# A change to a kernel

A Trainium2 kernel in raw Bass. Each change is traced through the code before it is run; then its result is given, and at the end why.

## The inputs

From the reference program:

~~~python
D_MODEL = 1024
BATCH = 1
SEQ = 256
DEPTH = 2
CHUNK = 64
PLE_DIM = 256
EPS = 1e-6
N_EVEN = (DEPTH + 1) // 2
N_ODD = DEPTH // 2
MIX_WIDTH = D_MODEL
A_HEADS = 8
A_HEAD_DIM = MIX_WIDTH // 2 // A_HEADS
A_WIDTH = A_HEADS * A_HEAD_DIM
GMLP_BLOCK = 128
B_WIDTH = MIX_WIDTH - A_WIDTH
CONV_W = 3
AB_IN = 2 * A_WIDTH + 3 * B_WIDTH
C_HEAD_DIM = 128
C_HEADS = D_MODEL // C_HEAD_DIM
C_WIDTH = C_HEADS * C_HEAD_DIM
D_FF = ((8 * D_MODEL // 3 + 127) // 128) * 128
N_EXPERTS = 8
TOP_K = 2
E_FF = 7 * D_MODEL // 2
kernel_name = "hybrid_gmlp_shortconv_hgrn2_moe_trunk"
_drawn_inputs = setup_inputs
def setup_inputs(seed: int = 0) -> dict:
    key = jax.random.key(seed)
    ks = iter(jax.random.split(key, 32))
    f32 = jnp.float32
    def nrm(shape, scale):
        return jax.random.normal(next(ks), shape, f32) * scale
    return {
        "x": nrm((BATCH, SEQ, D_MODEL), 1.0),
        "p": nrm((DEPTH, BATCH, SEQ, PLE_DIM), 1.0),
        "norm_g": 1.0 + nrm((DEPTH, 4, D_MODEL), 0.1),
        "w_in_ab": nrm((N_EVEN, D_MODEL, AB_IN), D_MODEL ** -0.5),
        "a_ln_g": 1.0 + nrm((N_EVEN, A_WIDTH), 0.1),
        "a_ln_b": nrm((N_EVEN, A_WIDTH), 0.1),
        "a_ws": nrm((N_EVEN, A_HEADS, GMLP_BLOCK, GMLP_BLOCK), GMLP_BLOCK ** -0.5),
        "a_bs": 1.0 + nrm((N_EVEN, A_HEADS, GMLP_BLOCK), 0.1),
        "b_conv": nrm((N_EVEN, CONV_W, B_WIDTH), CONV_W ** -0.5),
        "w_out_ab": nrm((N_EVEN, MIX_WIDTH, D_MODEL), MIX_WIDTH ** -0.5),
        "ffn_w_gu": nrm((N_EVEN, D_MODEL, 2 * D_FF), D_MODEL ** -0.5),
        "ffn_w_down": nrm((N_EVEN, D_FF, D_MODEL), D_FF ** -0.5),
        "w_in_c": nrm((N_ODD, D_MODEL, 4 * C_WIDTH), D_MODEL ** -0.5),
        "lb_param": nrm((DEPTH, C_WIDTH), 0.5),
        "c_onorm_g": 1.0 + nrm((N_ODD, C_WIDTH), 0.1),
        "w_out_c": nrm((N_ODD, C_WIDTH, D_MODEL), C_WIDTH ** -0.5),
        "w_router": nrm((N_ODD, D_MODEL, N_EXPERTS), D_MODEL ** -0.5),
        "b_router": nrm((N_ODD, N_EXPERTS), 0.01),
        "e_w_gu": nrm((N_ODD, N_EXPERTS, D_MODEL, 2 * E_FF), D_MODEL ** -0.5),
        "e_w_down": nrm((N_ODD, N_EXPERTS, E_FF, D_MODEL), E_FF ** -0.5),
        "ple_w_proj": nrm((DEPTH, PLE_DIM, D_MODEL), PLE_DIM ** -0.5),
        "ple_w_gate": nrm((DEPTH, D_MODEL, D_MODEL), D_MODEL ** -0.5),
    }
def setup_inputs(seed=0):
    import zlib
    import numpy as np
    out = dict(_drawn_inputs(seed))
    spreads = {}
    factors = {}
    for name, (base, spread) in spreads.items():
        noise = np.random.default_rng([zlib.crc32(name.encode()), seed]).standard_normal(out[name].shape)
        drawn = base * np.exp(spread * noise) if base else spread * noise
        out[name] = __import__('jax').numpy.asarray(drawn.astype(out[name].dtype))
    for name, factor in factors.items():
        out[name] = (out[name] * factor).astype(out[name].dtype)
    return out
~~~

## The kernel

This version passes the check below. Parts that the changes do not touch are left out, as marked.

~~~python
from contextlib import ExitStack
import concourse.bass as bass
from concourse import mybir
ALU = mybir.AluOpType
ACT = mybir.ActivationFunctionType
AXX = mybir.AxisListType.X
F32 = mybir.dt.float32
F32R = mybir.dt.float32r
BF16 = mybir.dt.bfloat16
I32 = mybir.dt.int32
U8 = mybir.dt.uint8
P = 128
RING = 6
RAW = 3
GW = 2048
HW = GW // 2
N = 512
EPS = 1e-6
V_N00, V_N02, V_N10, V_N12, V_LB0, V_LB1, V_ABS, V_CONV, V_COLS = 0, 8, 16, 24, 32, 40, 48, 56, 68
def trunk(nc, x_d, pT_d, columns_d, norm_g, w_in_ab, a_ln_g, a_ln_b, wsT_d, w_out_ab, ffn_w_gu,
          ffn_w_down, w_in_c, c_onorm_g, w_out_c, w_router, b_router, e_w_gu, e_w_down,
          ple_w_proj, ple_w_gate, out_d):
    _, SEQ, D = x_d.shape
    T = SEQ // P
    KT = D // P
    HK = KT // 2
    FF = ffn_w_down.shape[1]
    FB = FF // 256
    E = e_w_down.shape[1]
    EF = e_w_down.shape[2]
    EU = EF // N
    ITEM = 6 * EU
    XTRA = T * P * 2 // (P + 1)
    ITEMS = E + XTRA
# ... lines 35 to 40 left out
    G_PLE0 = G_FFN + 3 * FB
    G_INC = G_PLE0 + 5
    G_OUTC = G_INC + 16
    G_MOE = G_OUTC + 4
    assert G_MOE % RING == 0 and ITEM % RING == 0 and G_MOE % RAW == 0
    with ExitStack() as ctx:
# ... lines 47 to 51 left out
        w_hi = sb("w_hi", [P, RING, GW], F32R)
        w_lo = sb("w_lo", [P, RING, GW], F32R)
        x = sb("x", [P, T, D])
        xn = sb("xn", [P, T, D])
        xT_hi = sb("xT_hi", [P, KT, SEQ], F32R)
        xT_lo = sb("xT_lo", [P, KT, SEQ], F32R)
        gain = sb("gain", [P, D])
        hT_hi = sb("hT_hi", [P, N], F32R)
        hT_lo = sb("hT_lo", [P, N], F32R)
# ... lines 61 to 63 left out
        before = sb("before", [P, P])
        iota_c = sb("iota_c", [P, P])
        seg = sb("seg", [P, 7, P], U8)
        zeros = sb("zeros", [P, N], BF16)
        junk = sb("junk", [P, T * D], BF16)
        vcol = sb("vcol", [P, V_COLS])
        wr_split = sb("wr_split", [P, KT, 2 * E], F32R)
# ... lines 71 to 80 left out
        PS = ctx.enter_context(nc.psum_tensor("PS", [P, 8, N], F32))
        def area(k, n=1):
            return SC[:, 1024 * k:1024 * (k + n)]
        wr = SC[:, 1024:1024 + KT * E].rearrange("p (k e) -> p k e", k=KT)
# ... lines 85 to 98 left out
        pT_split = ((xT_hi[:, HK:KT, P:2 * P], xT_lo[:, HK:KT, P:2 * P]),
                    (xT_hi[:, HK:KT, 0:P], xT_lo[:, HK:KT, 0:P]))
        sg = junk[:, :].bitcast(F32)[:, 0:N]
        hh = junk[:, :].bitcast(F32)[:, N:2 * N]
        pT_in = SC[:, 4 * 1024 + 512:5 * 1024]
        embeds = (area(6, 2).rearrange("p (t c n) -> p t c n", t=T, c=2),
# ... lines 105 to 122 left out
        ybuf = nc.dram_tensor("ybuf", [ROWS + P, D], F32).ap()
        xbuf = nc.dram_tensor("xbuf", [SEQ, D], F32).ap()
        spare = seg[:, :, :].rearrange("p k n -> p (k n)").bitcast(F32)
# ... lines 126 to 132 left out
        ye_hi, ye_lo = xT_hi[:, :, P:2 * P], xT_lo[:, :, P:2 * P]
        sel = SC[:, 4 * 1024:4 * 1024 + T * P].rearrange("p (t c) -> p t c", t=T)
        x_full = [sem(f"x_full{t}") for t in range(T)]
        raw_full = [(sem(f"raw_full{i}a"), sem(f"raw_full{i}b")) for i in range(RING)]
        hi_done, lo_done, used = sem("hi_done"), sem("lo_done"), sem("used")
# ... lines 138 to 142 left out
        xT_psum, xT_act, xT_ready = sem("xT_psum"), sem("xT_act"), sem("xT_ready")
# ... lines 144 to 146 left out
        x_ready, y_half = sem("x_ready"), sem("y_half")
# ... lines 148 to 152 left out
        silu_done, h_ready, cur_step = sem("silu_done"), sem("h_ready"), sem("cur_step")
        hT_psum, hT_act, hT_ready = sem("hT_psum"), sem("hT_act"), sem("hT_ready")
        pT_act, pT_ready = sem("pT_act"), sem("pT_ready")
        gate_act = sem("gate_act")
# ... lines 157 to 174 left out
        stored = sem("stored")
        more_raw = [area(k, 2) for k in (2, 5, 7)]
        def raw_slot(g):
            return g % RAW if g < G_MOE else g % RING
        def raw_part(g, s):
            k = raw_slot(g)
            return raw[:, k, s * HW:(s + 1) * HW] if k < RAW else more_raw[k - RAW][:, s * HW:(s + 1) * HW]
        def raw_count(g, turns):
            if g < G_MOE:
                return turns * (16 * RING // RAW) + 16 * (g // RAW + 1)
            return turns * 16 + 16 * ((g - G_MOE) // RING + 1 + (G_MOE // RAW if g % RING < RAW else 0))
        def tile_bank(t, final):
            return 4 - 3 * t if final else 4 + 2 * t
        embed_banks = ((0, 1, 2, 3), (0, 3, 6, 7))
        Y_OUT, Y_FFN, Y_PLE0, Y_OUTC, Y_MOE, Y_PLE1 = 0, 2, 5, 7, 9, 10
        ROOT = D ** -0.5
        assert ROOT == 2.0 ** -5
        def o_bank(t):
            return 4 + 2 * t
        def level_bank(n):
            return 4 + 2 * (n % 2)
        def x_count(stage, t, c):
            return 2 * (stage * T + t) + c + 1
        def rstd(n, t):
            return ss[:, 6 + t:7 + t] if n == 0 else lbc[:, 2, 2 * (n - 1) + t:2 * (n - 1) + t + 1]
        def y_rstd(t):
            return lbc[:, 2, 6 + t:7 + t]
        block = ctx.enter_context(nc.Block())
        @block.sync
        def _(sp):
            def load(g, src, turns=0, first=False):
                back = RAW if g < G_MOE or first else RING
                for s in range(2):
                    part = slice(s * HW, (s + 1) * HW)
                    if g >= RAW:
                        sp.wait_ge(lo_done, turns * 2 * RING + (2 * (g - back) + s + 1))
                    sp.dma_start(raw_part(g, s), src[:, part]).then_inc(raw_full[raw_slot(g)][s], 16)
            sp.dma_start(x[:, 0, :], x_d[0, 0:P, :]).then_inc(x_full[0], 16)
            sp.dma_start(vcol[:, :], columns_d).then_inc(columns_full, 16)
            g = G_AB
            for c in (1, 2, 3, 4, 0):
                for h in range(2):
                    load(g, w_in_ab[2 * c + h])
                    if g == G_AB + 1:
                        sp.dma_start(x[:, 1, :], x_d[0, P:2 * P, :]).then_inc(x_full[1], 16)
# ... lines 220 to 230 left out
            with sp.Fori(0, (FB - 1) // 2) as it:
# ... lines 232 to 234 left out
            load_down(G_PLE0 - 1, FB - 1)
# ... lines 236 to 252 left out
            def unit_gu(g, e, u, turns, first=False):
                for q in range(4):
                    if first and q == RAW:
                        sp.wait_ge(o_ready, T)
                    src = e_w_gu[bass.ds(e, 1), bass.ds(u * 4 + q, 1), :, :]
                    load(g + q, src.rearrange("e g p n -> p (e g n)"), turns, first and q < RAW)
            def unit_down(g, e, u, turns):
                for j in range(2):
                    src = dn[bass.ds(e, 1), bass.ds(u * (N * D) + j * 256 * D, 256 * D)]
                    load(g + j, src.rearrange("e (p m) -> p (e m)", p=P), turns)
            def load_item(i, e, following):
                with sp.Fori(0, EU - 1) as u:
                    unit_gu(G_MOE + 4, e, u + 1, i * EU + u)
                    unit_down(G_MOE + 8, e, u, i * EU + u)
                if following is not None:
                    unit_gu(G_MOE + ITEM - 2, following, 0, i * EU)
                    unit_down(G_MOE + ITEM + 2, e, EU - 1, i * EU)
                else:
                    unit_down(G_MOE + ITEM - 2, e, EU - 1, i * EU)
                    load_proj(1, G_MOE + ITEM, i * EU)
            unit_gu(G_MOE, 0, 0, 0, True)
            sp.wait_ge(x_ready, x_count(3, T - 1, 1))
            with sp.Fori(0, E - 1) as i:
                load_item(i, i, i + 1)
            sp.wait_ge(table_ready, 1)
            last_item = sp.value_load(itab[0:1, 0:1], min_val=E - 1, max_val=ITEMS - 1)
            with sp.If(last_item > E - 1):
                with sp.Fori(E - 1, last_item) as i:
                    e = sp.value_load(itab[0:1, bass.ds(i - (E - 2), 1)], min_val=0, max_val=E - 1)
                    following = sp.value_load(itab[0:1, bass.ds(i - (E - 3), 1)], min_val=0, max_val=E - 1)
                    load_item(i, e, following)
# ... lines 284 to 295 stand in the diff
            def step(ins):
                count[0] += 1
                ins.then_inc(pool_step, 1)
                pool.wait_ge(pool_step, count[0])
            step(pool.memset(ident[:, :], 0.0))
            step(pool.affine_select(out=ident[:, :], in_=ident[:, :], compare_op=ALU.not_equal, fill=1.0, base=0,
                                    pattern=[[-1, P]], channel_multiplier=1))
            step(pool.memset(ones[:, :], 1.0))
            step(pool.affine_select(out=before[:, :], in_=ones[:, :], compare_op=ALU.is_gt, fill=0.0, base=0,
                                    pattern=[[1, P]], channel_multiplier=-1))
            pool.memset(zeros[:, :], 0.0).then_inc(consts, 1)
            pool.iota(iota_c[:, :].bitcast(I32), pattern=[[1, P]], base=0, channel_multiplier=0).then_inc(seg_in, 1)
            pool.iota(rt[:, 0:P].bitcast(I32), pattern=[[0, P]], base=0, channel_multiplier=1).then_inc(seg_in, 1)
            pool.wait_ge(lo_done, 2)
            pool.dma_start(wr[:, :, :], w_router).then_inc(router_full, 16)
            pool.dma_start(br[:, :], b_router[0:1, :].broadcast_to([P, E])).then_inc(router_full, 16)
            pool.dma_start(wsT, wsT_d).then_inc(ws_full, 16)
# ... lines 313 to 315 left out
            for n, v in enumerate(gains):
                if n:
                    pool.wait_ge(gain_free, n)
                pool.dma_start(gain[:, :], v.broadcast_to([P, D])).then_inc(gain_full, 16)
                if n == 2:
                    pool.dma_start(ybuf[0:ROWS, :].rearrange("(p a) (b c) -> p (a b) c", p=P, c=N // 2),
                                   zeros[:, :].bitcast(F32).unsqueeze(1).broadcast_to(
                                       [P, ROWS // P * D // (N // 2), N // 2])).then_inc(rows_zero, 16)
# ... lines 324 to 327 left out
            pool.wait_ge(x_ready, x_count(3, T - 1, 1))
# ... lines 329 to 334 left out
            last_item = pool.value_load(itab[0:1, 0:1], min_val=E - 1, max_val=ITEMS - 1)
# ... lines 336 to 341 left out
            with pool.Fori(0, last_item) as i:
# ... lines 343 to 347 left out
            write_rows(last_item)
            pool.wait_ge(rows_written, last_item * 16 + 16)
            pool.wait_ge(gat_done, last_item * 2 + 2)
# ... lines 351 to 354 left out
        def _(pe):
            def split_matmul(out, a_hi, a_lo, b_hi, b_lo, start, stop):
                pe.matmul(out, a_hi, b_hi, start=start, stop=False, skip_group_check=True)
                pe.matmul(out, a_lo, b_hi, start=False, stop=False, skip_group_check=True)
                return pe.matmul(out, a_hi, b_lo, start=False, stop=stop, skip_group_check=True)
            banks_of = ((0, 1), (2, 3), (4, 5), (6, 7), (4, 6), (5, 7), (4, 1), (5, 2))
            OUT, OUT_FINAL = 4, 6
            def part(g, s, t, pair, h, first, last):
                for j in (2 * s, 2 * s + 1):
                    r = slice(j * N, (j + 1) * N)
                    tok = slice(t * P, (t + 1) * P)
                    m = split_matmul(PS[:, banks_of[pair][t], :], xT_hi[:, HK * h + j, tok], xT_lo[:, HK * h + j, tok],
                                     w_hi[:, g % RING, r], w_lo[:, g % RING, r],
                                     first and j == 0, last and j == HK - 1)
                return m
            def half_granule(g, pair, h, first, last, turns=0):
                for s in range(2):
                    pe.wait_ge(lo_done, turns * 2 * RING + (2 * g + s + 1))
                    for t in range(T):
                        m = part(g, s, t, pair, h, first, last)
                    m.then_inc(used, 1)
            def seg(g, pair, h, t, first, last, ready=None, closing=False, turns=0):
                if ready is not None:
                    pe.wait_ge(xT_ready, 2 * (ready + t) + h + 1)
                for s in range(2):
                    if t == 0:
                        pe.wait_ge(lo_done, turns * 2 * RING + (2 * g + s + 1))
                    m = part(g, s, t, pair, h, first, last)
                    if t == T - 1:
                        m.then_inc(used, 1)
                if closing and t == 0:
                    m.then_inc(y_half, 1)
                return m
            def tile_by_tile(granules, ready, turn=(), closing=False, turns=0):
                for t in range(T):
                    for g, pair, h, first, last in granules:
                        if g == granules[-1][0] and t < len(turn):
                            turn[t]()
                        seg(g, pair, h, t, first, last, ready, closing and last, turns)
            def turn_half(src, t, b, final=False):
                for j in range(HK):
                    kt = HK * b + j
                    m = pe.transpose(PS[:, tile_bank(t, final) + b, j * P:(j + 1) * P], src[:, t, kt * P:(kt + 1) * P],
                                     ident[:, :])
                m.then_inc(xT_psum, 1)
            def turn_x(stage, t, final=False):
                for b in range(2):
                    pe.wait_ge(x_ready, x_count(stage, t, b))
# ... lines 403 to 414 left out
            for t in range(T):
                for k in range(4):
                    if t == 0 and k == 2:
                        load_turn(1)
                    seg(G_AB + k, k // 2, k % 2, t, k % 2 == 0, k % 2 == 1, 0)
# ... lines 420 to 446 left out
            seg(G_OUT, OUT, 1, 0, True, False)
# ... lines 448 to 453 left out
            seg(G_OUT + 1, OUT + 1, 1, 0, True, False)
            seg(G_OUT, OUT, 1, 1, True, False)
            pe.wait_ge(yaT_ready, 1)
            seg(G_OUT + 2, OUT, 0, 0, False, True, closing=True)
            seg(G_OUT + 3, OUT + 1, 0, 0, False, True, closing=True)
            seg(G_OUT + 1, OUT + 1, 1, 1, True, False)
            seg(G_OUT + 2, OUT, 0, 1, False, True)
            turn_x(0, 0)
            seg(G_OUT + 3, OUT + 1, 0, 1, False, True)
# ... lines 463 to 473 left out
            def down_part(g, r, c, t, start, stop):
                a = slice((r * T + t) * P, (r * T + t + 1) * P)
                w = slice(r * D + c * N, r * D + (c + 1) * N)
                return split_matmul(PS[:, 4 + 2 * t + c, :], hT_hi[:, a], hT_lo[:, a],
                                    w_hi[:, g % RING, w], w_lo[:, g % RING, w], start, stop)
            def ffn_down(g, n, turns=0, first=False):
                pe.wait_ge(hT_ready, n)
                for r in range(2):
                    pe.wait_ge(lo_done, turns * 2 * RING + (2 * g + r + 1))
# ... lines 483 to 485 left out
                    m.then_inc(used, 1)
            def ffn_last(g, n):
                pe.wait_ge(hT_ready, n)
                pe.wait_ge(lo_done, 2 * g + 2)
                for t in range(T):
                    for c in range(2):
                        for r in range(2):
                            m = down_part(g, r, c, t, False, r == 1)
                            if t == T - 1 and c == 1:
                                m.then_inc(used, 1)
                        if not (t == T - 1 and c == 1):
                            m.then_inc(y_half, 1)
            def gu_seg(k, t):
                seg(G_FFN + k, k // 2, k % 2, t, k % 2 == 0, k % 2 == 1, T)
# ... lines 500 to 512 left out
            with pe.Fori(0, (FB - 3) // 2) as it:
# ... lines 514 to 517 left out
            ffn_last(G_PLE0 - 1, FB)
            def proj_half(layer, g, kk, turns=0, counts=(1, 1)):
                pe.wait_ge(lo_done, turns * 2 * RING + (2 * g + kk + 1))
                for c in range(2):
                    for t in range(T):
                        a_hi, a_lo = (v[:, kk * T + t, :] for v in pT_split[layer])
                        w = slice(kk * D + c * N, kk * D + (c + 1) * N)
                        m = split_matmul(PS[:, embed_banks[layer][2 * c + t], :], a_hi, a_lo,
                                         w_hi[:, g % RING, w], w_lo[:, g % RING, w], kk == 0, kk == 1)
                if counts[kk]:
                    m.then_inc(used, counts[kk])
            def ple_gate(g, stage, xt, following, final, turns=0):
                pair = OUT_FINAL if final else OUT
# ... lines 531 to 542 left out
            def proj_part(n, s):
                h = n % 2
                pe.wait_ge(lo_done, 2 * (G_INC + n) + s + 1)
                for t in range(T):
                    m = part(G_INC + n, s, t, n // 2 % 2, h, h == 0, h == 1)
                m.then_inc(used, 1)
# ... lines 549 to 555 left out
            def level(n):
                pe.wait_ge(qk_ready, n + 1)
                for hd in range(HEADS):
                    for t in range(T):
                        tok = slice(t * P, (t + 1) * P)
                        if n == 0:
                            c = (hd % 2) * SEQ + t * P
                            m = pe.matmul(PS[:, 4 + hd // 2, c:c + P], kT[:, hd, tok], qT[:, hd, tok],
                                          start=True, stop=True, skip_group_check=True)
                        else:
                            w = 2 ** (n - 1)
                            c = (hd % 4 * T + t) * (P // 2)
                            m = pe.matmul(PS[:, level_bank(n) + hd // 4, c:c + P // 2].rearrange("p (m w) -> p m w", w=w),
                                          kT[:, hd, tok],
                                          qT[:, hd, tok].rearrange("p (m e w) -> p m e w", e=2, w=w)[:, :, 1, :],
# ... lines 571 to 622 left out
            seg(G_INC + 14, 1, 0, 0, True, False)
            weigh_values(1)
            seg(G_INC + 15, 1, 1, 0, False, True).then_inc(gate_half, 1)
            seg(G_INC + 14, 1, 0, 1, True, False)
# ... lines 627 to 631 left out
            seg(G_INC + 15, 1, 1, 1, False, True)
# ... lines 633 to 635 left out
            for t in range(T):
                tok = slice(t * P, (t + 1) * P)
# ... lines 638 to 641 left out
                for k in range(KT):
                    if k % HK == 0:
                        pe.wait_ge(xT_ready, 2 * (5 * T + t) + k // HK + 1)
                    o = 2 * E * t
                    pe.matmul(PS[:, 0, o:o + 2 * E], xT_hi[:, k, tok], wr_split[:, k, :],
                              start=(k == 0), stop=False, skip_group_check=True)
                    m = pe.matmul(PS[:, 0, o:o + E], xT_lo[:, k, tok], wr_hi[:, k, :],
                                  start=False, stop=(k == KT - 1), skip_group_check=True)
# ... lines 650 to 667 left out
                    m = pe.transpose(PS[:, 3, t * P:(t + 1) * P], sel[:, t, :], ident[:, :])
                m.then_inc(tsel_psum, 1)
            def turn_src():
                for t in range(T):
                    m = pe.matmul(PS[:, 3, 1:2], sel[:, t, :], token[:, t:t + 1], start=(t == 0), stop=(t == T - 1),
                                  skip_group_check=True)
                m.then_inc(src_psum, 1)
            def turn_xg(n):
                pe.wait_ge(x_rows, n * 16)
                for k in range(KT):
                    m = pe.transpose(PS[:, 6 + k // HK, (k % HK) * P:(k % HK + 1) * P], xg_rows[:, k * P:(k + 1) * P], ident[:, :])
                    if k % HK == HK - 1:
                        m.then_inc(gat_done, 1)
            def turn_rows():
                pe.matmul(PS[:, 3, 0:1], ident[:, :], marks[:, 3:4], start=True, stop=False, skip_group_check=True)
                for t in range(T):
# ... lines 684 to 691 stand in the diff
                        for j in range(HK):
                            if j % 2 == 0:
                                pe.wait_ge(lo_done, turns * 2 * RING + (2 * (g + 2 * side + h) + j // 2 + 1))
                            r = slice(j * N, (j + 1) * N)
                            s = (g + 2 * side + h) % RING
                            m = split_matmul(PS[:, side, :], xT_hi[:, HK * h + j, 0:P], xT_lo[:, HK * h + j, 0:P],
                                             w_hi[:, s, r], w_lo[:, s, r], h == 0 and j == 0, h == 1 and j == HK - 1)
                            if j % 2:
                                m.then_inc(used, 1)
            def unit_turn(n):
                pe.wait_ge(h_ready, n)
                hv = hh.rearrange("p (j q r) -> p j r q", j=2, r=2)
                for j in range(2):
                    for r in range(2):
                        c = (j * 2 + r) * P
                        m = pe.transpose(PS[:, 2, c:c + P], hv[:, j, r, :], ident[:, :])
                m.then_inc(hT_psum, 1)
            def unit_down(g, n, last, turns, first=False):
                pe.wait_ge(hT_ready, n)
                for j in range(2):
                    for r in range(2):
                        pe.wait_ge(lo_done, turns * 2 * RING + (2 * (g + j) + r + 1))
                        for c in range(2):
                            a = slice((j * 2 + r) * P, (j * 2 + r + 1) * P)
                            w = slice(r * D + c * N, r * D + (c + 1) * N)
                            s = (g + j) % RING
                            m = split_matmul(PS[:, 4 + c, :], hT_hi[:, a], hT_lo[:, a],
                                             w_hi[:, s, w], w_lo[:, s, w], first and j == 0 and r == 0,
                                             last and j == 1 and r == 1)
                        m.then_inc(used, 1)
            def last_down(g, n, turns):
                pe.wait_ge(hT_ready, n)
                for j, r, c in ((0, 0, 0), (0, 0, 1), (0, 1, 0), (0, 1, 1), (1, 0, 0), (1, 1, 0), (1, 0, 1), (1, 1, 1)):
                    if c == 0:
                        pe.wait_ge(lo_done, turns * 2 * RING + (2 * (g + j) + r + 1))
                    a = slice((j * 2 + r) * P, (j * 2 + r + 1) * P)
                    w = slice(r * D + c * N, r * D + (c + 1) * N)
                    s = (g + j) % RING
                    m = split_matmul(PS[:, 4 + c, :], hT_hi[:, a], hT_lo[:, a], w_hi[:, s, w], w_lo[:, s, w],
                                     False, j == 1 and r == 1)
                    if c == 1:
                        m.then_inc(used, 1)
# ... lines 734 to 748 stand in the diff
                def unit(u):
                    unit_gu(G_MOE + 4, i * EU + u)
                    unit_down(G_MOE + 8, i * EU + u + (FB + 1), False, i * EU + u)
                    unit_turn(i * EU + u + (FB + 2))
                with pe.Fori(1, EU - 2) as u:
                    unit(u)
                if not last:
                    turn_xg(i + 1)
                unit(EU - 2)
                if last:
                    pe.wait_ge(pT_ready, 2)
                    proj_half(1, G_MOE, 0, i * EU + EU, (0, 2))
                    pe.wait_ge(selT_ready, 1)
                    last_down(G_MOE + ITEM - 2, i * EU + (FB + EU), i * EU)
                else:
                    pe.wait_ge(dst_ready, i + 2)
                    turn_rows()
                    unit_gu(G_MOE + ITEM - 2, i * EU, i * 2 + 4)
                    unit_down(G_MOE + ITEM + 2, i * EU + (FB + EU), True, i * EU)
# ... lines 768 to 770 left out
            gather(0)
            gather(1)
            pe.wait_ge(cur_step, 1)
            turn_rows()
            warm(5)
            unit_gu(G_MOE, 0, 2)
            pe.wait_ge(table_ready, 1)
            last_item = pe.value_load(itab[0:1, 0:1], min_val=E - 1, max_val=ITEMS - 1)
            with pe.Fori(0, last_item) as i:
                item(i, False)
            item(last_item, True)
            for t, c in ((0, 0), (0, 1), (1, 0), (1, 1)):
                if t == 0:
                    pe.wait_ge(ye_ready, c + 1)
                o, q = PS[:, (4, 1)[t] + c, :], slice(HK * c, HK * (c + 1))
                pe.matmul(o, selT[:, t, :], ye_hi[:, q, :], start=True, stop=False, skip_group_check=True)
                pe.matmul(o, selT[:, t, :], ye_lo[:, q, :], start=False, stop=True,
# ... lines 788 to 799 stand in the diff
                for s in range(2):
                    part = slice(s * HW, (s + 1) * HW)
                    if g >= RING:
                        act.wait_ge(used, turns * 2 * RING + (2 * (g - RING) + s + 1))
                    act.wait_ge(raw_full[raw_slot(g)][s], raw_count(g, turns))
                    act.activation(w_hi[:, g % RING, part], raw_part(g, s), ACT.Copy).then_inc(hi_done, 1)
            def product(g, turns=0):
                act.wait_ge(used, turns * 2 * RING + 2 * g)
            def his(a, b):
                for g in range(a, b):
                    hi(g)
            def xT_half(t, n, v, b, final=False):
                act.wait_ge(xT_psum, 2 * T * n + 2 * t + b + 1)
                for j in range(HK):
                    kt, src = HK * b + j, PS[:, tile_bank(t, final) + b, j * P:(j + 1) * P]
                    m = act.activation(xT_hi[:, kt, t * P:(t + 1) * P], src, ACT.Copy,
# ... lines 816 to 820 left out
            def square_y(t, c, src):
                act.activation(junk[:, t * D + c * N:t * D + (c + 1) * N], src, ACT.Square, scale=ROOT,
# ... lines 823 to 825 left out
            def square_x(t):
                act.activation(junk[:, t * D:(t + 1) * D], x[:, t, :], ACT.Square, scale=ROOT,
# ... lines 828 to 847 left out
            product(G_AB + 2)
            by_tile(av, PS[:, 0:2, :], ACT.Gelu_apprx_tanh, 0, v_gelu)
            his(7, 9)
            product(G_AB + 4)
            by_tile(xb, PS[:, 2:4, :], ACT.Copy, 0, xb_ready)
            his(9, 12)
            product(G_AB + 8)
# ... lines 855 to 859 left out
            product(G_AB + 10)
            act.wait_ge(ybT_ready, 1)
            act.activation(xT_hi[:, HK:KT, :], ybT, ACT.Copy).then_inc(yb_act, 1)
            by_tile(uu, PS[:, 0:2, :], ACT.Gelu_apprx_tanh, 0, u_ready)
            act.wait_ge(yT_psum, 1)
            act.activation(xT_hi[:, 0:HK, :], PS[:, 0:2, :].rearrange("p b (k s) -> p (b k) s", k=2),
# ... lines 866 to 872 left out
            for c in range(2):
                product(G_OUT + 3 + c)
# ... lines 875 to 879 left out
            def silu(b):
# ... lines 881 to 883 left out
                m.then_inc(silu_done, 1)
# ... lines 885 to 887 left out
            product(G_FFN + 2)
# ... lines 889 to 892 left out
            product(G_FFN + 4)
# ... lines 894 to 898 left out
            product(G_FFN + 7)
# ... lines 900 to 902 left out
            with act.Fori(0, (FB - 3) // 2) as it:
                for j in range(2):
                    hi(27 + 3 * j, it)
                    hi(28 + 3 * j, it)
                    product(G_FFN + 10 + 3 * j, it)
# ... lines 908 to 913 left out
            def gate(t, c, final=False):
                act.activation(embeds[1 if final else 0][:, t, c, :], PS[:, tile_bank(t, final) + c, :], ACT.Sigmoid).then_inc(gate_act, 1)
            product(G_PLE0 - 2)
# ... lines 917 to 922 left out
            product(G_PLE0)
# ... lines 924 to 926 left out
            product(G_PLE0 + 1)
            xT(1, 2, None)
            his(52, 54)
            for t in range(T):
                if t:
                    his(54, 56)
                for c in range(2):
                    if t == 0:
                        act.wait_ge(y_half, Y_PLE0 + c + 1)
                    else:
                        product(G_PLE0 + 3 + 2 * c)
                    gate(t, c)
                xT(t, 3, V_N10)
                act.wait_ge(x_ready, x_count(2, t, 1))
                square_x(t)
            his(56, 59)
            product(G_INC + 2)
            by_tile(f_nat[:, :, 0:N], PS[:, 0:2, :], ACT.Copy, 2, f_evac)
            his(59, 61)
            product(G_INC + 4)
            by_tile(f_nat[:, :, N:D], PS[:, 2:4, :], ACT.Copy, 2, f_evac)
            his(61, 62)
            product(G_INC + 6)
            by_tile(q_nat[:, :, 0:N], PS[:, 0:2, :], ACT.Copy, 2, q_evac)
            for b in range(4):
                act.wait_ge(fT_psum, b + 1)
                act.activation(fT[:, 2 * b:2 * b + 2, :], PS[:, 4 + b, :].rearrange("p (h s) -> p h s", h=2),
                               ACT.Sigmoid).then_inc(fT_act, 1)
            his(62, 64)
            product(G_INC + 8)
            by_tile(q_nat[:, :, N:D], PS[:, 2:4, :], ACT.Copy, 2, q_evac)
# ... lines 958 to 962 left out
            product(G_INC + 10)
            by_tile(iv[:, :, 0:N], PS[:, 0:2, :], ACT.Copy, 2, i_evac)
            his(66, 68)
            product(G_INC + 12)
            by_tile(iv[:, :, N:D], PS[:, 2:4, :], ACT.Copy, 2, i_evac)
            his(68, 70)
            product(G_INC + 14)
            act.wait_ge(qk_ready, 4)
            by_tile(gg[:, :, 0:N], PS[:, 0:2, :], ACT.Silu, 2, g_evac)
# ... lines 972 to 977 left out
            for t in range(T):
                if t == 0:
                    act.wait_ge(gate_half, 1)
                else:
                    product(G_INC + 16)
                act.activation(gg[:, t, N:D], PS[:, 2 + t, :], ACT.Silu, scale=rstd(2, t)).then_inc(g_evac, 1)
# ... lines 984 to 994 left out
            act.wait_ge(x_ready, x_count(3, 0, 1))
# ... lines 996 to 998 left out
            for c in range(2):
                product(G_OUTC + 2 + 2 * c)
# ... lines 1001 to 1010 left out
            def xg(n):
                for b in range(2):
                    act.wait_ge(gat_done, n * 2 + (b - 1))
                    for j in range(HK):
                        k = HK * b + j
                        m = act.activation(xT_hi[:, k, 0:P], PS[:, 6 + b, j * P:(j + 1) * P], ACT.Copy,
                                           scale=vcol[:, V_N12 + k:V_N12 + k + 1])
                    m.then_inc(xg_act, 1)
            def unit_silu():
                act.activation(sg, PS[:, 0, :], ACT.Silu).then_inc(silu_done, 1)
# ... lines 1021 to 1023 left out
            def output(g, turns):
                product(g, turns)
                act.activation(yo, PS[:, 4:6, :].rearrange("p b n -> p (b n)"), ACT.Copy).then_inc(y_evac, 1)
            def item(i, last):
                product(G_MOE + 2, i * EU)
# ... lines 1029 to 1031 left out
                hT(i * EU + (FB + 1), 2)
# ... lines 1033 to 1038 left out
                def unit(u, end):
                    for q in (10, 11, 12):
                        hi(G_MOE + q, i * EU + u)
                    product(G_MOE + 8, i * EU + u)
# ... lines 1043 to 1050 left out
                    hT(i * EU + u + (FB + 2), 2)
# ... lines 1052 to 1065 left out
            last_item = act.value_load(itab[0:1, 0:1], min_val=E - 1, max_val=ITEMS - 1)
            with act.Fori(0, last_item) as i:
                item(i, False)
            item(last_item, True)
            ended = last_item * EU + EU
            for c in range(2):
                if c == 0:
                    act.wait_ge(y_half, Y_MOE + 1)
                else:
                    product(G_MOE, ended)
                act.activation(ye_hi[:, HK * c:HK * (c + 1), :],
                               PS[:, 4 + c, :].rearrange("p (k c) -> p k c", k=HK), ACT.Copy).then_inc(ye_act, 1)
            def square_acc(t):
                for c in range(2):
                    act.wait_ge(acc_done, T + 2 * t + c + 1)
                    square_y(t, c, acc[:, t, c * N:(c + 1) * N])
            square_acc(0)
            hi(G_MOE + 4, ended)
            xT_half(0, 6, None, 0, True)
            product(G_MOE + 1, ended)
            xT_half(0, 6, None, 1, True)
            square_acc(1)
            for c in range(2):
                act.wait_ge(y_half, Y_PLE1 + c + 1)
# ... lines 1090 to 1098 stand in the diff
            def emit(ins):
                count[0] += 1
                ins.then_inc(dve_step, 1)
            def settle():
                dve.wait_ge(dve_step, count[0])
            def step(ins):
                emit(ins)
                settle()
            def lo(g, turns=0):
                for s in range(2):
                    part = slice(s * HW, (s + 1) * HW)
                    dve.wait_ge(hi_done, turns * 2 * RING + (2 * g + s + 1))
                    dve.tensor_tensor(w_lo[:, g % RING, part], raw_part(g, s), w_hi[:, g % RING, part].bitcast(F32),
                                      ALU.subtract).then_inc(lo_done, 1)
            def los(a, b):
                for g in range(a, b):
# ... lines 1115 to 1136 left out
            def weigh_y(t, c, gains, src):
                dve.wait_ge(gain_full, 16 * gains)
                m = dve.tensor_tensor(yx[:, t, c, :] if gains == 5 else yg[t][:, c, :], src, gain[:, c * N:(c + 1) * N], ALU.mult)
# ... lines 1140 to 1150 left out
            def add_y(stage, t):
                for c in range(2):
                    xc = x[:, t, c * N:(c + 1) * N]
                    dve.scalar_tensor_tensor(out=xc, in0=yx[:, t, c, :] if stage == 4 else yg[t][:, c, :], scalar=y_rstd(t), in1=xc,
                                             op0=ALU.mult, op1=ALU.add).then_inc(x_ready, 1)
            def xT_half(t, n, v, b, final=False):
                dve.wait_ge(xT_act, 2 * T * n + 2 * t + b + 1)
                for j in range(HK):
                    kt, src = HK * b + j, PS[:, tile_bank(t, final) + b, j * P:(j + 1) * P]
                    dst, up = xT_lo[:, kt, t * P:(t + 1) * P], xT_hi[:, kt, t * P:(t + 1) * P].bitcast(F32)
# ... lines 1161 to 1165 left out
                m.then_inc(xT_ready, 1)
# ... lines 1167 to 1199 left out
            for lv in range(7):
                dve.tensor_scalar(seg[:, lv, :], cmp, float(2 ** lv), None, ALU.is_ge)
# ... lines 1202 to 1222 left out
            dve.wait_ge(used, 2 * (G_AB + 6))
# ... lines 1224 to 1253 left out
            dve.tensor_tensor(xT_lo[:, HK:KT, :], ybT, xT_hi[:, HK:KT, :].bitcast(F32), ALU.subtract).then_inc(yb_ready, 1)
# ... lines 1255 to 1257 left out
            for h in range(AH):
                src = PS[:, 2 + h // 4, (h % 4) * P:(h % 4 + 1) * P].rearrange("p (t d) -> p t d", t=T)
                cols = slice(h * AD, (h + 1) * AD)
# ... lines 1261 to 1265 left out
            dve.tensor_tensor(xT_lo[:, 0:HK, :], PS[:, 0:2, :].rearrange("p b (k s) -> p (b k) s", k=2),
                              xT_hi[:, 0:HK, :].bitcast(F32), ALU.subtract).then_inc(yaT_ready, 1)
# ... lines 1268 to 1275 left out
            for c in range(2):
                dve.wait_ge(used, 2 * (G_OUT + 3 + c))
# ... lines 1278 to 1284 left out
            def hidden(n, b):
                dve.wait_ge(silu_done, n)
                for t in range(T):
                    cols = slice(t * 256, (t + 1) * 256)
# ... lines 1289 to 1304 left out
            with dve.Fori(0, (FB - 3) // 2) as it:
# ... lines 1306 to 1316 left out
            def embed_half(n, t, c):
                g, xc = embeds[n][:, t, c, :], x[:, t, c * N:(c + 1) * N]
                dve.wait_ge(gate_act, 2 * T * n + 2 * t + c + 1)
                step(dve.tensor_tensor(g, g, PS[:, embed_banks[n][2 * c + t], :], ALU.mult))
                dve.tensor_tensor(xc, xc, g, ALU.add).then_inc(x_ready, 1)
            def embed(n, t):
                for c in range(2):
                    embed_half(n, t, c)
# ... lines 1325 to 1332 left out
            dve.wait_ge(used, 2 * G_PLE0)
# ... lines 1334 to 1340 left out
            for t in range(T):
                if t:
                    los(54, 56)
                embed(0, t)
# ... lines 1345 to 1356 left out
            def meet(lv):
# ... lines 1358 to 1362 left out
                else:
# ... lines 1364 to 1366 left out
                    mask = seg[:, lv - 1, :].unsqueeze(1).rearrange(odd, e=2, w=w)[:, :, :, 1, :]
# ... lines 1368 to 1397 left out
            def gains_of(part, count):
                dve.wait_ge(g_evac, count)
                dve.wait_ge(gain_full, 48)
                return dve.tensor_tensor(part[0], part[0], part[1], ALU.mult)
            def norm_o(t):
                dve.wait_ge(o_sq, t + 1)
                heads = slice(t * HEADS, (t + 1) * HEADS)
# ... lines 1405 to 1411 left out
            def gate_o(t):
                step(gains_of((gg[:, t, N:D], gain[:, N:D]), 2 + t))
                dve.tensor_tensor(oo[:, t, :], oo[:, t, :], gg[:, t, :], ALU.mult).then_inc(o_ready, 1)
                dve.wait_ge(o_ready, t + 1)
            step(gains_of((gg[:, :, 0:N], gain[:, 0:N].unsqueeze(1).broadcast_to([P, T, N])), 1))
# ... lines 1417 to 1437 left out
            for c in range(2):
                dve.wait_ge(used, 2 * (G_OUTC + 2 + 2 * c))
# ... lines 1440 to 1510 left out
            def xg(n):
                for b in range(2):
                    dve.wait_ge(xg_act, n * 2 + (b - 1))
                    for j in range(HK):
                        k = HK * b + j
                        m = dve.scalar_tensor_tensor(out=xT_lo[:, k, 0:P], in0=PS[:, 6 + b, j * P:(j + 1) * P],
                                                     scalar=vcol[:, V_N12 + k:V_N12 + k + 1],
                                                     in1=xT_hi[:, k, 0:P].bitcast(F32), op0=ALU.mult, op1=ALU.subtract)
# ... lines 1519 to 1554 left out
            last_item = dve.value_load(itab[0:1, 0:1], min_val=E - 1, max_val=ITEMS - 1)
            lo(77)
            def unit_hidden(n):
                dve.wait_ge(silu_done, n)
                dve.tensor_tensor(hh, sg, PS[:, 1, :], ALU.mult).then_inc(h_ready, 1)
            def rank_gates():
                dve.wait_ge(rows_psum, last_item + 1)
                dve.wait_ge(dst_ready, last_item + 1)
                emit(dve.tensor_copy(cur[:, 0, :].unsqueeze(2), tab[:, 1, :, bass.ds(last_item + 1, 1)]))
# ... lines 1564 to 1574 left out
            def item(i, last):
                unit_hidden(i * EU + (FB + 1))
                lo(G_MOE + 7, i * EU)
                hT(i * EU + (FB + 1), 2)
# ... lines 1579 to 1583 left out
                def unit(u, end):
                    for q in (10, 11, 12):
                        lo(G_MOE + q, i * EU + u)
                    unit_hidden(i * EU + u + (FB + 2))
# ... lines 1588 to 1596 left out
                    hT(i * EU + u + (FB + 2), 2)
# ... lines 1598 to 1609 left out
            dve.wait_ge(used, 2 * (G_MOE + 4))
            with dve.Fori(0, last_item) as i:
# ... lines 1612 to 1616 left out
            item(last_item, True)
# ... lines 1618 to 1621 left out
            def add_acc(t):
                for c in range(2):
                    dve.wait_ge(sc_done, 2 * t + c + 1)
                    part = acc[:, t, c * N:(c + 1) * N]
                    dve.scalar_tensor_tensor(out=part, in0=PS[:, (4, 1)[t] + c, :], scalar=cur[:, 0, t:t + 1], in1=part,
                                             op0=ALU.mult, op1=ALU.add).then_inc(acc_done, 1)
            def weigh_acc(t):
                for c in range(2):
                    dve.wait_ge(acc_done, T + 2 * t + c + 1)
                    weigh_y(t, c, 5, acc[:, t, c * N:(c + 1) * N])
            add_acc(0)
            weigh_acc(0)
            stats_y(3, 0)
            add_y(4, 0)
            add_acc(1)
            xT(0, 6, None, True)
            weigh_acc(1)
            stats_y(3, 1)
            add_y(4, 1)
            lo(G_MOE + 4, last_item * EU + EU)
# ... lines 1642 to 1648 stand in the diff
_LAID_OUT = ["x", "pT", "columns", "norm_g", "w_in_ab", "a_ln_g", "a_ln_b", "a_wsT", "w_out_ab", "ffn_w_gu",
             "ffn_w_down", "w_in_c", "c_onorm_g", "w_out_c", "w_router", "b_router", "e_w_gu", "e_w_down",
             "ple_w_proj", "ple_w_gate"]
def granules(w, sides=1, columns=512):
    n, rows, m = w.shape
    w = w.reshape(n, 2, 4, P, sides, m // sides // columns, columns)
    w = w.transpose(0, 5, 1, 3, 2, 4, 6)
    return w.reshape(n, 2 * m // sides // columns, P, 4 * sides * columns)
def expert_granules(w):
    n, rows, m = w.shape
    w = w.reshape(n, 2, 4, P, 2, m // 1024, 512)
    w = w.transpose(0, 5, 4, 1, 3, 2, 6)
    return w.reshape(n, 4 * (m // 1024), P, GW)
def kernel(**inputs):
    import numpy as _np
    import concourse.bacc as _bacc
# ... lines 1665 to 1686 left out
~~~

## The check

Each version is built for the chip and then run in the instruction-level simulator with its race detector on. The run must end, and the outputs must be finite and agree with the reference within bounds. A version can fail by a data race, a semaphore race, a deadlock, NaN or inf, wrong values, a read of memory that it has not written, or a refusal by the build. The simulator fills memory that was never written with NaN and refuses most reads of bytes that still belong to an earlier tile. The race detector takes semaphore waits and drains, with what follows from them, as order. Queue order serves between TensorE's matmuls and transposes, except in the row-tile case below; on another engine it does not order a compute instruction's write after an earlier compute instruction's read, whatever the distance. It also counts as data races, when nothing orders them, two engines on one PSUM bank and 32-partition quadrant, reads included; two matmuls from different row tiles of one tiling mode into one bank and quadrant; and two Pool instructions in which different Q7 cores both read or both write the same 16 partitions, the cores being counted from each operand's start partition. A wait on an engine's compute instruction covers its earlier compute instructions. Most reads of SBUF or PSUM bytes last written under another tensor's name are refused, padding included.

## Change 1, to the kernel above

~~~diff
--- before.py
+++ after.py
@@ -284,12 +284,11 @@
             e = sp.value_load(itab[0:1, bass.ds(last_item - (E - 2), 1)], min_val=0, max_val=E - 1)
             load_item(last_item, e, None)
             load_gate(1, G_MOE + 1, last_item * EU + EU)
-            for t in range(T):
-                for c in range(2):
-                    sp.wait_ge(x_ready, x_count(5, t, c))
-                    sp.dma_start(out_d[0, t * P:(t + 1) * P, c * N:(c + 1) * N],
-                                 x[:, t, c * N:(c + 1) * N]).then_inc(stored, 16)
-            sp.wait_ge(stored, 32 * T)
+            for t, a, b, count in ((0, 0, N, x_count(5, 0, 0)), (0, N, D, x_count(5, 0, 1)), (1, 0, N, x_count(5, 1, 0)),
+                                   (1, N, N + N // 2, x_count(5, 1, 1)), (1, N + N // 2, D, x_count(5, 1, 1) + 1)):
+                sp.wait_ge(x_ready, count)
+                sp.dma_start(out_d[0, t * P:(t + 1) * P, a:b], x[:, t, a:b]).then_inc(stored, 16)
+            sp.wait_ge(stored, 16 * 5)
         @block.gpsimd
         def _(pool):
             count = [0]
@@ -684,8 +683,8 @@
                     m = pe.matmul(PS[:, 3, 0:1], sel[:, t, :], cur[:, 1, t:t + 1], start=False, stop=(t == T - 1),
                                   skip_group_check=True)
                 m.then_inc(rows_psum, 1)
-            def unit_gu(g, turns, tokens=None, sides=(0, 1)):
-                for side in sides:
+            def unit_gu(g, turns, tokens=None):
+                for side in range(2):
                     for h in range(2):
                         if tokens is not None and side == 0:
                             pe.wait_ge(xg_ready, tokens + (h - 1))
@@ -734,15 +733,13 @@
                     elif j == 1 and r == 1:
                         m.then_inc(y_half, 1)
             def item(i, last):
-                pe.wait_ge(silu_done, i * EU + (FB + 1))
-                unit_gu(G_MOE + 4, i * EU, None, (0,))
                 unit_turn(i * EU + (FB + 1))
                 if last:
                     turn_sel()
                 else:
                     pe.wait_ge(sel_ready, i + 2)
                     turn_src()
-                unit_gu(G_MOE + 4, i * EU, None, (1,))
+                unit_gu(G_MOE + 4, i * EU)
                 pe.wait_ge(y_evac, i + 1)
                 unit_down(G_MOE + 8, i * EU + (FB + 1), False, i * EU, True)
                 unit_turn(i * EU + (FB + 2))
@@ -788,12 +785,25 @@
                           skip_group_check=True).then_inc(sc_done, 1)
             proj_half(1, G_MOE, 1, last_item * EU + EU, (0, 2))
             turn_x(4, 0, True)
+            def last_seg(g):
+                pe.wait_ge(xT_ready, 2 * (6 * T + T - 1) + 2)
+                tok = slice((T - 1) * P, T * P)
+                for u in range(2):
+                    for j in range(HK):
+                        r = slice(j * N + u * (N // 2), j * N + (u + 1) * (N // 2))
+                        m = split_matmul(PS[:, banks_of[OUT_FINAL + 1][T - 1], u * (N // 2):(u + 1) * (N // 2)],
+                                         xT_hi[:, HK + j, tok], xT_lo[:, HK + j, tok], w_hi[:, g % RING, r],
+                                         w_lo[:, g % RING, r], False, j == HK - 1)
+                    m.then_inc(used, 1)
             for t in range(T):
                 for j in range(4):
                     if t == 0 and j == 2:
                         turn_x(4, 1, True)
-                    seg(G_MOE + 1 + j, OUT_FINAL + j // 2, j % 2, t, j % 2 == 0, j % 2 == 1, 6 * T, j % 2 == 1,
-                        last_item * EU + EU)
+                    if (t, j) == (T - 1, 3):
+                        last_seg(G_MOE + 4)
+                    else:
+                        seg(G_MOE + 1 + j, OUT_FINAL + j // 2, j % 2, t, j % 2 == 0, j % 2 == 1, 6 * T, j % 2 == 1,
+                            last_item * EU + EU)
         @block.scalar
         def _(act):
             def hi(g, turns=0):
@@ -1090,9 +1100,12 @@
                 gate(0, c, True)
                 if c == 0:
                     xT(1, 6, None, True)
-            for c in range(2):
-                product(G_MOE + 3 + 2 * c, ended)
-                gate(1, c, True)
+            product(G_MOE + 3, ended)
+            gate(1, 0, True)
+            for u in range(2):
+                part = slice(u * (N // 2), (u + 1) * (N // 2))
+                act.wait_ge(used, ended * 2 * RING + 2 * (G_MOE + 4) + u + 1)
+                act.activation(embeds[1][:, 1, 1, part], PS[:, tile_bank(1, True) + 1, part], ACT.Sigmoid).then_inc(gate_act, 1)
         @block.vector
         def _(dve):
             count = [0]
@@ -1642,7 +1655,13 @@
             embed_half(1, 0, 0)
             xT(1, 6, None, True)
             embed_half(1, 0, 1)
-            embed(1, 1)
+            embed_half(1, 1, 0)
+            for u in range(2):
+                part = slice(u * (N // 2), (u + 1) * (N // 2))
+                g, xc = embeds[1][:, 1, 1, part], x[:, 1, N + u * (N // 2):N + (u + 1) * (N // 2)]
+                dve.wait_ge(gate_act, 4 * T + u)
+                step(dve.tensor_tensor(g, g, PS[:, embed_banks[1][3], part], ALU.mult))
+                dve.tensor_tensor(xc, xc, g, ALU.add).then_inc(x_ready, 1)
 _INS = ["x", "p", "norm_g", "w_in_ab", "a_ln_g", "a_ln_b", "a_ws", "a_bs", "b_conv", "w_out_ab", "ffn_w_gu",
         "ffn_w_down", "w_in_c", "lb_param", "c_onorm_g", "w_out_c", "w_router", "b_router", "e_w_gu", "e_w_down",
         "ple_w_proj", "ple_w_gate"]
~~~

### Trace

1. Hunks in order.
   - SP: the four final stores become five, waiting on `x_ready`. The last half tile is cut at column N + N//2, and the final wait is `stored` 80.
   - PE `unit_gu`: the `sides` argument is gone.
   - PE `item`: the `silu_done` wait and the early side-0 pass are gone. One full `unit_gu(G_MOE + 4, i * EU)` follows `turn_src`/`turn_sel` (banks 0 and 1).
   - PE tail: new `last_seg(G_MOE + 4)` replaces the last `seg`. It writes one bank in two column halves, with one `used` increment per half.
   - ACT tail: the last gate becomes two half Sigmoids, each waiting on `used` and incrementing `gate_act`.
   - DVE tail: the last `embed_half` becomes two halves with two `x_ready` increments.

2. SP counts. `x_count(5, t, c)` is 2*(10 + t) + c + 1, so 21, 22, 23, 24, and the fifth store waits for 25. DVE raises `x_ready` once in each of `embed_half(1,0,0)`, `(1,0,1)` and `(1,1,0)`, reaching 23. The two new halves then bring it to 24 and 25. Half u=0 covers columns 512..767 of tile 1, which is the fourth store's range N to N + N//2. Half u=1 covers 768..1023, the fifth's. Five DMAs at 16 each give `stored` 80, so `sp.wait_ge(stored, 16 * 5)` is met exactly. The count is waited on only at its full value, so an intermediate value misleads nobody.

3. `item`: does the full `unit_gu` overwrite bank 0 while ACT still reads it? The removed line was `pe.wait_ge(silu_done, i * EU + (FB + 1))`, which protected bank 0 from ACT's `act.activation(sg, PS[:, 0, :], ACT.Silu)`. Now `unit_turn(i * EU + (FB + 1))` comes first and waits `h_ready` for the same number. DVE's `unit_hidden` waits `silu_done` for that number, reads `PS[:, 1, :]`, and only then increments `h_ready`. The wait therefore covers both the ACT read of bank 0 and the DVE read of bank 1, and everything behind it on PE is ordered after both reads.

4. `item`: can the later side-0 pass starve someone? Granules G_MOE+4 and +5 now release `used` after `hT_psum` and after the `sel_ready` wait. The weight loop needs that release for `hi(G_MOE + 10)`, which waits for both halves of granule G_MOE+4. On DVE, `lo(G_MOE + 10)` sits in `unit`, after `unit_hidden` and `hT` of the first unit. The printed `lo(G_MOE + 7)` needs only the hi copy, whose slot was freed by G_MOE+1, used before this item point. What feeds `sel_ready` stands in left-out lines. No printed line makes it depend on `used` of G_MOE+4 or +5. The order of granules on `used` is still 4, 5, 6, 7.

5. `last_seg`, waits and operands. The replaced `seg` had t=1, h=1 and waited `xT_ready` for 2*(12+1)+1+1 = 28; the new line waits 2*(6*2+1)+2 = 28. The `lo_done` wait was in `seg` only for t == 0. For granule G_MOE+4 that was the t=0, j=3 call, which waited for both s halves earlier on PE, so all four weight quarters are ready. The column slice `j*N + u*256` to `j*N + (u+1)*256` stays inside the 2048-wide slot, and every (j, u) pair together covers it once. Operands are SBUF and the output is PSUM with 256 fp32 columns within one bank, which is legal.

6. `last_seg`, accumulation. Granule G_MOE+3 (j=2, t=1) wrote the whole bank with `start=True` on its first matmul, setting all 512 columns' bits. The halves use start False, so each adds onto its own columns. The sums are right.

7. `used` counts. With turns = `ended`, granules before G_MOE+4 bring the base to ended*12 + 2*(G_MOE+4). The first `m.then_inc(used, 1)`, after u=0, gives +1; the second gives +2. ACT waits for `... + 2 * (G_MOE + 4) + u + 1`, so +1 for u=0 and +2 for u=1. Only PE increments the semaphore here, in order. The numbers agree.

8. Which bank does each side touch? PE writes `banks_of[OUT_FINAL + 1][T - 1]` = banks_of[7][1], and entry 7 is (5, 2), so bank 2. ACT reads `tile_bank(1, True) + 1` = 4 - 3 + 1 = 1, plus 1, so bank 2. Both cover all 128 partitions, hence all four quadrants.

9. What orders ACT's first half read against PE's second half? Once the u=0 matmuls end, `used` reaches +1 and ACT may start the Sigmoid over `PS[:, 2, 0:256]`. PE runs straight into u=1: twelve matmuls (four j, three terms) write `PS[:, 2, 256:512]`. There is no `pe.wait_ge` inside the u loop, and nothing after ACT's read signals PE before those writes. The columns are disjoint, but the bank and quadrants are the same. The Trainium skill's PSUM page states that a TensorE write with a ScalarE read in one bank and quadrant collides even at disjoint columns, raising an error and mostly giving the reader wrong data. The check counts exactly that pair as a data race. In the removed code, `product(G_MOE + 5, ended)` waited for +2, after every write to bank 2.

10. Could an ACT delay hide it? ACT must first finish `gate(1, 0, True)`, which waits `product(G_MOE + 3, ended)`, satisfied earlier. Even if ACT were late in time, no semaphore supplies the missing order. The detector judges by waits, so the pair stays unordered.

11. The DVE half. `gate_act` reaches 7 after `gate(1, 0, True)`; the halves give 8 and 9. DVE waits `4 * T + u` = 8 and 9. It reads `embed_banks[1][3]` = bank 7, written by `proj_half` earlier, so it does not meet bank 2. The product into `g` is followed by `step`, which settles before the add. Each half of `g` and `x` is separate bytes.

12. Weighing. The stores, `item`, `used`, `gate_act` and `x_ready` counts hold on the printed lines. The fault is in the tail: ACT reads bank 2 while PE has unordered writes to the same bank and quadrants, on every schedule. Values and termination look sound otherwise. The forecast is a data race by PSUM bank conflict.

Verdict before the run: it fails with a data race (chance of passing: 4 in 100).

### Result

The version failed with a data race.

~~~text
PsumBankConflict: PSUM bank conflict (core 0): Activation READ(PS) and the earlier PE WRITE(PS) both use PSUM bank 2, partitions 0-31, and nothing orders them: the earlier instruction is PE instruction #6716 and engine Activation is only synchronized with PE instructions through #6704.
Prior Instruction I-4489 :  PE Matmult out=[dt.float32@PS_set+1280:[[4096, 128], [1, 256]]] in=[dt.float32r@w_lo_set+9984:[[12288, 128], [1, 256]], dt.float32r@xT_hi_set+1920:[[2048, 128], [1, 128]]] start_tensor_calc=False stop_tensor_calc=True tile_size=(128, 128) tile_position=(0, 0)  update:S[used]++1
Current Instruction I-5765 : ACT Activation wait:S[used]>=R[Activation_tmp_5762] out=[dt.float32@SC_set+1536:[[9224, 128], [1, 256]]] in=[dt.float32@PS_set+1024:[[4096, 128], [1, 256]], 0, 1, 0] func=ActivationFunctionType.Sigmoid  update:S[gate_act]++1
~~~

## Trying a fix

Step 9 of the trace found this fault. Activation's READ at PS+1024 covers bank 2, columns 0-255; the earlier PE WRITE at PS+1280 is the u=1 half, columns 256-511. PE #6716 is unordered, since the wait on `used` reaches only #6704. The u=1 sum needs another bank, and bank 4 is free after `gate(0, 0, True)`.

~~~diff
--- before.py
+++ after.py
@@ -786,13 +786,16 @@
             proj_half(1, G_MOE, 1, last_item * EU + EU, (0, 2))
             turn_x(4, 0, True)
-            def last_seg(g):
+            def last_seg(g, h):
                 pe.wait_ge(xT_ready, 2 * (6 * T + T - 1) + 2)
                 tok = slice((T - 1) * P, T * P)
                 for u in range(2):
+                    if h == 0 and u == 1:
+                        pe.wait_ge(gate_act, 2 * T + 1)
+                    bank = (banks_of[OUT_FINAL + 1][T - 1], banks_of[OUT_FINAL][0])[u]
                     for j in range(HK):
                         r = slice(j * N + u * (N // 2), j * N + (u + 1) * (N // 2))
-                        m = split_matmul(PS[:, banks_of[OUT_FINAL + 1][T - 1], u * (N // 2):(u + 1) * (N // 2)],
-                                         xT_hi[:, HK + j, tok], xT_lo[:, HK + j, tok], w_hi[:, g % RING, r],
-                                         w_lo[:, g % RING, r], False, j == HK - 1)
+                        m = split_matmul(PS[:, bank, u * (N // 2):(u + 1) * (N // 2)],
+                                         xT_hi[:, HK * h + j, tok], xT_lo[:, HK * h + j, tok], w_hi[:, g % RING, r],
+                                         w_lo[:, g % RING, r], h == 0 and j == 0, h == 1 and j == HK - 1)
                     m.then_inc(used, 1)
             for t in range(T):
@@ -800,6 +803,6 @@
                     if t == 0 and j == 2:
                         turn_x(4, 1, True)
-                    if (t, j) == (T - 1, 3):
-                        last_seg(G_MOE + 4)
+                    if t == T - 1 and j >= 2:
+                        last_seg(G_MOE + 1 + j, j % 2)
                     else:
                         seg(G_MOE + 1 + j, OUT_FINAL + j // 2, j % 2, t, j % 2 == 0, j % 2 == 1, 6 * T, j % 2 == 1,
@@ -1106,5 +1109,6 @@
                 part = slice(u * (N // 2), (u + 1) * (N // 2))
                 act.wait_ge(used, ended * 2 * RING + 2 * (G_MOE + 4) + u + 1)
-                act.activation(embeds[1][:, 1, 1, part], PS[:, tile_bank(1, True) + 1, part], ACT.Sigmoid).then_inc(gate_act, 1)
+                act.activation(embeds[1][:, 1, 1, part], PS[:, tile_bank(1 - u, True) + 1 - u, part],
+                               ACT.Sigmoid).then_inc(gate_act, 1)
         @block.vector
         def _(dve):
~~~

Both granules now sum u=0 in bank 2 and u=1 in bank 4, so the first Sigmoid shares no bank with PE's remaining writes. Each bank has its own start, and each granule still gives two `used` increments. `gate_act` at 5 covers the last read of tile 0's bank 4 and needs only an earlier `y_half`, so no deadlock is expected. The main risk is a left-out user of bank 4 or a fault after this point that the first message hid. Chance of passing: 90 in 100.

The patched version passed the check.

The run confirms in the simulator that banks 2 and 4 with the `gate_act` wait at 5 close the conflict; the patched version was not run on a chip. The patch cures the fault and gives up no part of the change. "The u=1 sum needs another bank" is too strong: ACT could instead wait for both `used` increments, losing the overlap. No run tested the wait at 5 alone.

## Why change 1 failed

The deciding rule is that two engines on one PSUM bank and quadrant need an order even on disjoint columns; it stands in the check and in the Trainium skill's PSUM page. Before the change, `product(G_MOE + 5, ended)` held the Sigmoid until the whole bank was written.

A chip would be harmed too when the accesses overlap: the PSUM page reports `PSUM_COLLISION` and mostly wrong reads (not run).

The trace in hindsight. The forecast was right. Steps 8 and 9 decided it, and both hold in their conclusions; step 8 only miswrites its sum, since `tile_bank(1, True)` is 4 - 3 = 1 and adding 1 gives bank 2. The counts recount: `x_ready` 21 to 25, `xT_ready` 28, `gate_act` 8 and 9, `stored` 80. Step 4 rested partly on left-out lines for `sel_ready`. The patched version keeps the merged `unit_gu`, the five stores and the split DVE tail, so the doubts of steps 2, 3, 4 and 11 are settled for the simulator. The trace named no second fault, and the patched version showed none.

To carry over. When a matmul output is split by columns so that a reader can start on the first part early, check that the parts lie in different PSUM banks, or that the writes that continue wait for the read; disjoint columns of one bank still conflict with writes that nothing orders against the read. Check also that a bank taken for the second part is waited on for its previous reader.
